# A change to a kernel

A Trainium2 kernel in raw Bass. Each change is traced through the code before it is run; then its result is given, and at the end why.

## The inputs

From the reference program:

~~~python
D_MODEL = 1024
BATCH = 1
SEQ = 1024
DEPTH = 1
HEAD_DIM = 64
ATTN_WIDTH = 3 * D_MODEL // 4
N_ATTN_HEADS = ATTN_WIDTH // HEAD_DIM
CONV_WIDTH = D_MODEL - ATTN_WIDTH
MIX_WIDTH = ATTN_WIDTH + CONV_WIDTH
IN_WIDTH = 4 * ATTN_WIDTH + 4 * CONV_WIDTH
CONV_K = 3
DILATED_PATTERNS = ((128, 1), (512, 4), (2048, 16))
BLOCK = 128
ROPE_THETA = 10000.0
NORM_EPS = 1e-6
N_MEM = 256
EPS = 1e-6
MLSTM_HEADS = 4
MLSTM_HEAD_DIM = D_MODEL // MLSTM_HEADS
MLSTM_DIM = MLSTM_HEADS * MLSTM_HEAD_DIM
MLSTM_CHUNK = 128
CONV_WIDTH_2 = 4
SGU_GROUPS = 8
SGU_GROUP_DIM = D_MODEL // SGU_GROUPS
SGU_DIM = SGU_GROUPS * SGU_GROUP_DIM
SGU_CHUNK = 128
N_BRANCH = 2
IN_WIDTHS = (2 * MLSTM_DIM, MLSTM_DIM, MLSTM_DIM, MLSTM_HEADS, MLSTM_HEADS, SGU_DIM, SGU_DIM, N_BRANCH * D_MODEL)
IN_DIM = sum(IN_WIDTHS)
SPLIT_POINTS = tuple(int(s) for s in np.cumsum(IN_WIDTHS)[:-1])
XATTN_HEADS = 4
XATTN_HEAD_DIM = D_MODEL // XATTN_HEADS
XATTN_DIM = XATTN_HEADS * XATTN_HEAD_DIM
def setup_inputs(seed=0):
    out = dict(first_inputs(seed))
    for name, value in second_inputs(seed + 1).items():
        if name != "x":
            out[name + "_2"] = value
    return out
def setup_inputs(seed=0):
    import zlib
    import numpy as np
    out = dict(_drawn_inputs(seed))
    spreads = {}
    factors = {'norm_post_g': 4.059,
     'norm_mix_g_2': 3.753,
     'b_gate_2': 8.0,
     'conv_b_2': 49.031,
     'mh_norm_g_2': 6.629,
     'sgu_norm_g_2': 8.0,
     'b_s_2': 5.117,
     'norm_x_g_2': 8.0,
     'norm_mem_g_2': 8.0,
     'norm_moe_g_2': 3.042,
     'b_rg_2': 34.19,
     'b_re_2': 19.67,
     'norm_f_g_2': 7.917}
    for name, (base, spread) in spreads.items():
        noise = np.random.default_rng([zlib.crc32(name.encode()), seed]).standard_normal(out[name].shape)
        drawn = base * np.exp(spread * noise) if base else spread * noise
        out[name] = __import__('jax').numpy.asarray(drawn.astype(out[name].dtype))
    for name, factor in factors.items():
        out[name] = (out[name] * factor).astype(out[name].dtype)
    return out
~~~

## The kernel

This version passes the check below. Parts that the changes do not touch are left out, as marked.

~~~python
from contextlib import ExitStack
import numpy as np
import concourse.bass as bass
from concourse import mybir
F32 = mybir.dt.float32
F32R = mybir.dt.float32r
I32 = mybir.dt.int32
U32 = mybir.dt.uint32
ALU = mybir.AluOpType
ACT = mybir.ActivationFunctionType
AX = mybir.AxisListType.X
P = 128
D = 1024
S = 1024
KC = D // P
NT = S // P
# ... lines 17 to 24 left out
MH, MD, MV = 4, 256, 257
# ... lines 26 to 59 left out
class Tally:
    def __init__(self, nc, ctx, name):
        self.sem, self.n = ctx.enter_context(nc.semaphore(name)), 0
# ... lines 63 to 66 left out
class Core:
    def __init__(self, nc, io, ctx):
        self.nc, self.io, self.ctx, self.in_use = nc, io, ctx, []
        self.small = ctx.enter_context(nc.sbuf_tensor("const_small", [P, CONST_AT["cos"]], F32))
        self.const_in, self.const_rest = (ctx.enter_context(nc.semaphore(n)) for n in ("const_in", "const_rest"))
        self.dve_chain = Tally(nc, ctx, "dve_chain")
        self.act_chain = Tally(nc, ctx, "act_chain")
        self.pool_chain = Tally(nc, ctx, "pool_chain")
    def sem(self, name):
        self.in_use.append(self.nc.alloc_semaphore(name=name))
        return self.in_use[-1]
# ... lines 78 to 92 left out
class Split:
    def __init__(self, nc, stack, name, shape, side=None):
        self.hi = stack.enter_context(nc.sbuf_tensor(f"{name}_hi", shape, F32R, side=side))
        self.lo = stack.enter_context(nc.sbuf_tensor(f"{name}_lo", shape, F32R, side=side))
class Weights:
    def __init__(self, c, stack, tag, sources, groups, R=12, pre=KC, first=None, side=None):
        nc, tag = c.nc, f"{tag}_w"
        self.c, self.tag, self.sources, self.groups, self.R, self.pre = c, tag, sources, groups, R, pre
# ... lines 101 to 105 left out
        self.hi_done, self.lo_done = c.sem(f"{tag}_hi_done"), c.sem(f"{tag}_lo_done")
        self.chunk_used = c.sem(f"{tag}_chunk_used")
        self.done, self.freed = c.sem(f"{tag}_done"), c.sem(f"{tag}_freed")
        self.sems = self.raw_in + [self.hi_done, self.lo_done, self.chunk_used, self.done, self.freed]
# ... lines 110 to 114 left out
        self.last = {i: max((g for g, x in enumerate(groups) if x[0] == i), default=0) for i in range(len(sources))}
        self.n_chunks = KC * len(sources)
# ... lines 117 to 125 left out
        return self.lo1[:, slot, :] if slot < self.n_first else self.lo2[:, slot - self.n_first, :]
    def part(self, i0, i1):
# ... lines 128 to 134 stand in the diff
        for q in range(q0, 2 * len(self.sources) if q1 is None else q1):
            pieces, w = self.sources[q // 2]
            if q >= 2:
                sp.wait_ge(self.lo_done, 4 * (q - 1))
            at, k0 = 0, KC // 2 * (q % 2)
            for src in pieces:
                wide = src.shape[-1]
                sp.dma_start(self.half(q, w)[:, :, at:at + wide], src[:, k0:k0 + KC // 2, :]
                             ).then_inc(self.raw_in[q % 2], 16)
                at += wide
    def round_hi(self, engine, emit, n):
        w = self.sources[n // KC][1]
        q = n // (KC // 2)
        engine.wait_ge(self.raw_in[q % 2], self.landed[q])
        if n >= self.R:
            i, k = divmod(n - self.R, KC)
            if k == KC - 1:
                engine.wait_ge(self.done, self.last[i] + 1)
            else:
                engine.wait_ge(self.chunk_used, (KC - 1) * i + k + 1)
        emit(self.hi(n)[:, 0:w], self.half(q, w)[:, n % (KC // 2), :]).then_inc(self.hi_done, 1)
    def take_lo(self, engine, emit, n):
        w = self.sources[n // KC][1]
        engine.wait_ge(self.hi_done, n + 1)
        emit(self.lo(n)[:, 0:w], self.half(n // (KC // 2), w)[:, n % (KC // 2), :],
             self.hi(n)[:, 0:w].bitcast(F32), ALU.subtract).then_inc(self.lo_done, 1)
    def prepare(self, pool, n0=0, n1=None):
# ... lines 162 to 169 stand in the diff
            return
# ... lines 171 to 173 left out
        if g == 0:
            for n in range(self.pre, KC):
# ... lines 176 to 191 left out
class Banks:
    N = 4
    def __init__(self, c, stack, tag):
        self.c, self.tag = c, tag
        self.two = [stack.enter_context(c.nc.psum_tensor(f"{tag}_ps", [P, 2, BANK], F32)), None]
    def extend(self, stack):
        self.two[1] = stack.enter_context(self.c.nc.psum_tensor(f"{self.tag}_ps_rest", [P, 2, BANK], F32))
    def __call__(self, g):
        return self.two[g % 4 // 2][:, g % 2, :]
def run_ahead(pe, weights, hT, banks, steps):
    for g, k in steps:
        i, kind, a, w, t = weights.groups[g]
        if g == weights.first[i]:
            pe.wait_ge(weights.lo_done, KC * i + k + 1)
# ... lines 206 to 212 left out
def matmul_groups(pe, weights, hT, ps, n_banks, span=None, begun=0):
# ... lines 214 to 263 left out
    weights = Weights(c, stack, "p1", sources, groups, R=11, pre=0)
    weights.at = at
    return weights
class HeadBuffers:
    def __init__(self, c, stack):
        nc = c.nc
        with nc.sbuf_tensor("conv_z", [P, 4, S], F32) as self.conv_z:
            pass
        self.spare = stack.enter_context(nc.sbuf_tensor("att_first", [P, 3, S], F32R))
        self.logc = stack.enter_context(nc.sbuf_tensor("logc", [P, S], F32))[:, :]
        self.v_rows = stack.enter_context(nc.sbuf_tensor("att_v", [P, 2, 2 * BANK], F32R))
        self.v = self.v_rows[:, :, :].rearrange("p b (t d) -> p b t d", t=NT)
        self.q, self.k = [self.spare[:, 0, :], None], [self.spare[:, 1:3, :], None]
        self.logc_in = c.sem("logc_in")
        self.qk_in, self.v_in = [c.sem(f"att_qk_in{b}") for b in range(2)], [c.sem(f"att_v_in{b}") for b in range(2)]
# ... lines 279 to 281 left out
    def load_qk(self, engine, h, half, q_dram, k_dram):
        b, hp, at = h % 2, h // 2, slice(HD * (h % 2), HD * (h % 2) + HD)
        to = slice(HD * half, HD * half + HD)
        engine.dma_start(self.q[b][to, :].bitcast(F32), q_dram[half, hp, at, :]).then_inc(self.qk_in[b], 16)
        for part in range(2):
            engine.dma_start(self.k[b][to, part, :].bitcast(F32), k_dram[part, hp, at, :]).then_inc(self.qk_in[b], 16)
    def load_v(self, engine, h, v_dram):
        engine.dma_start(self.v[:, h % 2, :, :].bitcast(F32), v_dram[:, h * P:(h + 1) * P
                                                                     ].rearrange("(t p) d -> p t d", p=P)
                         ).then_inc(self.v_in[h % 2], 16)
def project_first(c, weights, hT, q_dram, k_dram, v_dram, mixT, heads):
# ... lines 293 to 297 left out
    NB, SLOTS = 4, 4
    n_xs, n_x, n_sq, n_gain = mixT[:, 0:2, :], mixT[:, 2:2 + SLOTS, :], mixT[:, 6, :], mixT[:, 7, :]
    with ExitStack() as s:
# ... lines 301 to 312 left out
        ps = s.enter_context(nc.psum_tensor("p1_ps", [P, NB, BANK], F32))
# ... lines 314 to 318 left out
        qk_out, v_out = [c.sem(f"qk_out{b}") for b in range(2)], [c.sem(f"v_out{b}") for b in range(2)]
# ... lines 320 to 394 left out
                def take_lo(g):
                    dve.wait_ge(rot_hi, g + 1)
                    if g >= 2:
                        dve.wait_ge(lo_out[g % 2], 32 * (g // 2))
                    nc.vector.tensor_tensor(qk_lo[:, g % 2, :, :], pt[:, g % 2, :].rearrange("p (j n) -> p j n", j=4),
                                            qk_hi[:, g % 2, :, :].bitcast(F32), ALU.subtract).then_inc(rot_lo, 1)
                def scale_rows(t):
                    dve.wait_ge(rms_ready, t + 1)
                    c.vstep(dve, nc.vector.reciprocal(ss[:, 2, t:t + 1], ss[:, 1, t:t + 1]))
                    if t == 0:
                        dve.wait_ge(g_in, 16)
                    if t >= 2:
                        dve.wait_ge(turned, t - 1)
                    nc.vector.scalar_tensor_tensor(n_xs[:, t % 2, :], n_x[:, t % SLOTS, :], ss[:, 2, t:t + 1], n_gain,
                                                   ALU.mult, ALU.mult).then_inc(scaled, 1)
# ... lines 410 to 559 left out
def attention(c, heads, q_dram, k_dram, v_dram, mixT, next_weights):
# ... lines 561 to 598 left out
    with ExitStack() as s:
# ... lines 600 to 613 left out
        logc_in, qk_in, v_in = heads.logc_in, heads.qk_in, heads.v_in
# ... lines 615 to 635 left out
        with nc.Block() as block:
# ... lines 637 to 738 left out
            def _(dve):
# ... lines 740 to 752 left out
                def take_lo(n):
                    g, j = group_of(n)
                    at = first_column(g, j)
                    dve.wait_ge(hi_kept, n + 1)
                    m = turn_at["block", n]
                    nc.vector.tensor_tensor(pT_lo[:, n % 4, at:], ps_t[:, m % 2, at:], pT_hi[:, n % 4, at:].bitcast(F32),
                                            ALU.subtract).then_inc(lo_kept, 1)
# ... lines 760 to 816 left out
def out_weights(c, stack, tag, w):
# ... lines 818 to 825 stand in the diff
        self.first_hi, self.first_lo = c.sem(f"{tag}_first_hi"), c.sem(f"{tag}_first_lo")
        self.sems = [self.done, self.rounded, self.rest, self.first_hi, self.first_lo]
    def multiply(self, pe, weights, cols):
        pe.wait_ge(self.first_lo, 1)
        for n in range(2):
            for k in range(KC):
                if k % 2 == 0:
                    pe.wait_ge(weights.lo_done, KC * n + k + 2)
                ins = products(pe, self.ps[:, n, :], (self.m_hi[:, 0, k, :], cols[:, k, 0:P]),
                               (weights.hi(KC * n + k), weights.lo(KC * n + k)), k == 0, k == KC - 1)
        ins.then_inc(self.done, 1)
def project_out(c, tag, weights, plain, cols, src, dst, gain, hT_lo=None, post_gain=None, next_weights=None, keep=None,
                router=None, early=None, ahead=None, begun=None):
    nc = c.nc
# ... lines 840 to 846 stand in the diff
        if post_gain is not None:
            pg = s.enter_context(nc.sbuf_tensor(f"{tag}_pg", [P, D], F32, side="right"))
        ss = s.enter_context(nc.sbuf_tensor(f"{tag}_ss", [P, 6, NT], F32, side="right"))
        eps = s.enter_context(nc.sbuf_tensor(f"{tag}_eps", [P, 1], F32, side="right"))
        if begun:
            second = s.enter_context(nc.psum_tensor(f"{tag}_ps_second", [P, 2, BANK], F32))
# ... lines 853 to 874 left out
        def rows(t):
# ... lines 876 to 878 left out
        with nc.Block() as block:
# ... lines 880 to 927 left out
            def _(pe):
# ... lines 929 to 962 left out
                if ahead:
                    banks, steps, at, tiles = ahead
# ... lines 965 to 1006 left out
            def _(dve):
                def take_lo(t):
                    dve.wait_ge(h_hi, t + 1)
                    nc.vector.tensor_tensor(tile(hT_lo, t), pt[:, :].rearrange("p (k n) -> p k n", k=KC),
                                            tile(cols, t).bitcast(F32), ALU.subtract).then_inc(h_lo, 1)
# ... lines 1012 to 1068 left out
SGU_PANELS, GATE_PANELS, QKV_PANELS = (0, 6), (6, 10), (10, 16)
def spatial_gate(c, weights, hT, ps, yb_dram, y_out):
    nc, io = c.nc, c.io
    groups = weights.groups
    span, halves, chunks = weights.part(*SGU_PANELS)
    per = len(span) // 3
    NB = 4
    yb_t = yb_dram.rearrange("(t p) d -> t p d", p=P)
    with ExitStack() as s:
# ... lines 1078 to 1092 left out
        with nc.Block() as block:
# ... lines 1094 to 1144 left out
                        nc.scalar.activation(ss[:, NT:], ss[:, 0:NT], ACT.Sqrt, scale=1.0 / D,
                                             bias=eps[:, :]).then_inc(rms_ready, 1)
# ... lines 1147 to 1152 stand in the diff
                dve.wait_ge(rms_ready, 1)
# ... lines 1154 to 1183 left out
def output_gate(c, weights, hT, ps, og_dram, y_out, out):
    nc, io = c.nc, c.io
    groups = weights.groups
    span, halves, chunks = weights.part(*GATE_PANELS)
    NB = 4
    og_t = og_dram.rearrange("(t p) d -> t p d", p=P)
    with ExitStack() as s:
        og = s.enter_context(nc.sbuf_tensor("og", [P, NT, D], F32))
# ... lines 1192 to 1196 left out
        with nc.Block() as block:
            @block.sync
            def _(sp):
# ... lines 1200 to 1202 left out
                for t in range(NT):
                    sp.wait_ge(gated, NT + t + 1)
                    sp.dma_start(og_t[t], og[:, t, :]).then_inc(out, 16)
# ... lines 1206 to 1232 left out
            def _(dve):
                dve.wait_ge(bias_in, 32)
                gates = 0
                for g in span:
# ... lines 1237 to 1246 left out
                    oo = og[:, t, n * BANK:(n + 1) * BANK]
                    c.vstep(dve, nc.vector.tensor_tensor(oo, oo, ga[:, g % NB, :], ALU.mult))
                    nc.vector.tensor_tensor(oo, oo, gain[:, n * BANK:(n + 1) * BANK], ALU.mult).then_inc(gated, 1)
R_I, R_F, R_B, R_A = range(4)
# ... lines 1251 to 1256 stand in the diff
        self.wide = stack.enter_context(c.nc.sbuf_tensor("ml_wide", [P, 2, 2 * MH * P], F32, side="right"))
        self.kept, self.landed = c.sem("ml_rows_kept"), [c.sem(f"ml_wide_in{b}") for b in range(2)]
    def rows(self, n):
        return self.wide[0:MH, n, :]
    def keep(self, engine):
        for n in range(2):
            engine.dma_start(self.dram[n], self.rows(n)).then_inc(self.kept, 16)
    def load(self, engine, t):
        for n in range(2):
            engine.dma_start(self.chunk(t, n), self.dram[n, :, t * P:(t + 1) * P].partition_broadcast(P)
                             ).then_inc(self.landed[t % 2], 16)
    def wait(self, engine, t):
# ... lines 1269 to 1275 stand in the diff
    span, halves, chunks_ = weights.part(*QKV_PANELS)
    NB, NSUB, TAPS = 4, 2 * D // P, 4
    g0 = span.start
    n_q, n_v = g0 + NT, g0 + NT + 2 * NSUB
    v_rows = v_dram.rearrange("(t p) d -> t p d", p=P)
    maxima, carry = wide_rows.rows(0), wide_rows.rows(1)
    with ExitStack() as s:
        rows = s.enter_context(nc.sbuf_tensor("ml_rows", [MH, 4, S], F32))
        m = s.enter_context(nc.sbuf_tensor("ml_m", [MH, NT + 1], F32))
# ... lines 1285 to 1291 stand in the diff
        wif_split = Split(nc, s, "w_if", [P, KC, 36])
# ... lines 1293 to 1296 left out
        small_in, if_in, wif_ready = c.sem("qkv_small_in"), c.sem("if_in"), c.sem("wif_ready")
        done, freed, if_done = weights.done, weights.freed, c.sem("if_done")
        pads, conv_ready, silu_done = c.sem("qk_pads"), c.sem("qk_conv_ready"), c.sem("qk_silu_done")
        qk_out, v_out = [c.sem(f"qk2_out{b}") for b in range(2)], [c.sem(f"v2_out{b}") for b in range(2)]
# ... lines 1301 to 1304 left out
        with nc.Block() as block:
# ... lines 1306 to 1313 stand in the diff
                    at = IF_AT + 4 * k
                    with nc.allow_non_contiguous_dma(reason="8 columns, once"):
# ... lines 1316 to 1352 left out
            def _(act):
                def silu(j):
# ... lines 1355 to 1358 left out
                    act.dma_start(qk_dram[j], y[:, j % 2, :]).then_inc(qk_out[j % 2], 16)
# ... lines 1360 to 1413 left out
            def _(dve):
# ... lines 1415 to 1425 left out
                nc.vector.tensor_scalar(rows[:, R_T, :], rows[:, R_T, :], 1.0, None, ALU.add).then_inc(absd, 1)
# ... lines 1427 to 1451 left out
                nc.vector.tensor_scalar(rows[:, R_FLOOR, :], rows[:, R_FLOOR, :], -1.0, None, ALU.mult).then_inc(diffs, 1)
                for j in range(NSUB):
                    dve.wait_ge(freed, n_q + 2 * (j + 1))
                    if j >= 2:
                        dve.wait_ge(qk_out[j % 2], 16 * (j // 2))
# ... lines 1457 to 1464 left out
                dve.wait_ge(turned, 1)
# ... lines 1466 to 1472 stand in the diff
    with ExitStack() as s:
# ... lines 1474 to 1482 stand in the diff
        den = s.enter_context(nc.sbuf_tensor("ml_den", [P, 2], F32))
        ss = s.enter_context(nc.sbuf_tensor("ml_ss", [P, 3, MH], F32))
        eps = s.enter_context(nc.sbuf_tensor("ml_eps", [P, 1], F32))
        og = s.enter_context(nc.sbuf_tensor("ml_og", [P, 2, D], F32))
        yb = s.enter_context(nc.sbuf_tensor("ml_yb", [P, D], F32))
        never = s.enter_context(nc.sbuf_tensor("ml_never", [P, P], F32))
        p_s = out.ps[:, 1, :].rearrange("p (h n) -> p h n", h=MH)
# ... lines 1490 to 1496 stand in the diff
        n_done, c_done, m_turned = c.sem("ml_n_done"), c.sem("ml_c_done"), c.sem("ml_m_turned")
        e_pre, e_exp, se_ready = c.sem("ml_e_pre"), c.sem("ml_e_exp"), c.sem("ml_se_ready")
        kn_ready, q_scaled = c.sem("ml_kn_ready"), c.sem("ml_q_scaled")
        h_ready, c_ready = c.sem("ml_h_ready"), c.sem("ml_c_ready")
        rstd_ready, rows_scaled = c.sem("ml_rstd_ready"), c.sem("ml_rows_scaled")
        rms_ready, m_ready, m_kept = c.sem("ml_rms"), c.sem("ml_m_ready"), c.sem("ml_m_kept")
# ... lines 1503 to 1539 stand in the diff
                for t in range(NT):
                    if t + 1 < NT:
# ... lines 1542 to 1544 left out
                        c.gstep(pool, nc.gpsimd.tensor_tensor(m, m, og[:, t % 2, :], ALU.mult))
                        pool.wait_ge(yb_in, 16 * (t + 1))
                        nc.gpsimd.tensor_tensor(m, m, yb[:, :], ALU.add).then_inc(m_ready, 1)
                        pool.wait_ge(m_ready, t + 1)
                        pool.dma_start(yb[:, :], yb_t[t + 1]).then_inc(yb_in, 16)
                    if t + 2 < NT:
                        pool.dma_start(og[:, t % 2, :], og_t[t + 2]).then_inc(og_in[t % 2], 16)
# ... lines 1552 to 1555 left out
            def _(pe):
                def scores(t):
                    if t >= 1:
                        pe.wait_ge(se_ready, t)
                    pe.wait_ge(qk_in[t % 3], 32 * (t // 3 + 1))
# ... lines 1561 to 1580 left out
                for t in range(NT):
# ... lines 1582 to 1586 left out
                    pe.wait_ge(q_scaled, t + 1)
                    pe.wait_ge(v_in[t % 2], 16 * (t // 2 + 1))
                    for h in range(MH):
# ... lines 1590 to 1596 stand in the diff
                            ins = pe.matmul(p_n[:, u % 2, 0:MV], qs[:, t % 2, 2 * h + k, :], st[:, h, k, :],
                                            start=False, stop=(k == 1))
                        ins.then_inc(n_done, 1)
                        pe.wait_ge(kn_ready, u + 1)
                        if u >= 1:
# ... lines 1602 to 1608 stand in the diff
                pe.wait_ge(se_ready, NT)
                out.multiply(pe, next_weights, out_cols)
# ... lines 1611 to 1613 left out
            def _(dve):
                def gaps(t):
                    wide_rows.wait(dve, t)
# ... lines 1617 to 1622 left out
                    ins.then_inc(e_pre, 1)
                def weigh(t):
                    dve.wait_ge(e_exp, t + 1)
                    dve.wait_ge(s_done, t + 1)
                    if t >= 2:
                        dve.wait_ge(n_done, MH * (t - 1))
                    nc.vector.scalar_tensor_tensor(se[:, t % 2, :, :], e[:, :, :], R, p_s[:, :, :], ALU.mult, ALU.mult
                                                   ).then_inc(se_ready, 1)
                def scale_queries(t):
                    wide_rows.wait(dve, t)
                    dve.wait_ge(qk_in[t % 3], 32 * (t // 3 + 1))
                    if t >= 2:
                        dve.wait_ge(n_done, MH * (t - 1))
                    nc.vector.tensor_tensor(qs[:, t % 2, :, :].rearrange("p (h k) n -> p h k n", k=2),
                                            qk(t)[:, 0:KC, :].rearrange("p (h k) n -> p h k n", k=2),
                                            wide_rows.chunk(t, 1).unsqueeze(2).to_broadcast([P, MH, 2, P]),
                                            ALU.mult).then_inc(q_scaled, 1)
                def head(t, h):
                    u = MH * t + h
                    dve.wait_ge(n_done, u + 1)
                    n = p_n[:, u % 2, :]
                    if u >= 1:
                        dve.wait_ge(h_ready, u)
                    c.vstep(dve, nc.vector.tensor_scalar(den[:, 0:1], n[:, MD:MV], -1.0, cols[:, t, C_FLOOR, h:h + 1],
                                                         ALU.mult, ALU.max))
                    c.vstep(dve, nc.vector.tensor_tensor(den[:, 0:1], n[:, MD:MV], den[:, 0:1], ALU.max))
                    c.vstep(dve, nc.vector.reciprocal(den[:, 1:2], den[:, 0:1]))
                    if t >= 2 and h == 0:
                        dve.wait_ge(m_turned, t - 1)
                    nc.vector.tensor_scalar(hh[:, t % 2, h * MD:(h + 1) * MD], n[:, 0:MD], den[:, 1:2], None, ALU.mult
                                            ).then_inc(h_ready, 1)
                    dve.wait_ge(c_done, u + 1)
                    sh = st[:, h, :, :]
                    nc.vector.scalar_tensor_tensor(sh, sh, decay[:, h, t:t + 1], p_c[:, :, 0:MV], ALU.mult, ALU.add
                                                   ).then_inc(c_ready, 1)
# ... lines 1658 to 1662 left out
                def mix_last():
# ... lines 1664 to 1667 left out
                    for h in range(MH):
                        m, at = hh[:, t % 2, h * MD:(h + 1) * MD], slice(h * MD, (h + 1) * MD)
                        ins = nc.vector.scalar_tensor_tensor(m, m, ss[:, 2, h:h + 1], og[:, t % 2, at], ALU.mult, ALU.mult)
                    c.vstep(dve, ins)
                    nc.vector.tensor_tensor(hh[:, t % 2, :], hh[:, t % 2, :], yb[:, :], ALU.add).then_inc(m_ready, 1)
                def out_low(t, signal):
                    sl = slice(t * P, (t + 1) * P)
# ... lines 1675 to 1681 stand in the diff
                gaps(0)
                weigh(0)
                scale_queries(0)
                for t in range(NT):
# ... lines 1686 to 1690 left out
                    if t == NT - 1:
                        dve.wait_ge(out.first_hi, 1)
# ... lines 1693 to 1701 stand in the diff
                invert_rms(NT - 1)
                mix_last()
            @block.scalar
            def _(act):
                def exps(t):
                    act.wait_ge(e_pre, t + 1)
                    nc.scalar.activation(e[:, :, :], e[:, :, :], ACT.Exp, scale=-1.0).then_inc(e_exp, 1)
                def keys(t):
# ... lines 1710 to 1712 left out
                    for h in range(MH):
                        nc.scalar.activation(kn[:, h * MD:(h + 1) * MD], p_t[:, h * MD:(h + 1) * MD],
                                             ACT.Copy, scale=cols[:, t, C_WS, h:h + 1]).then_inc(kn_ready, 1)
                def scale_rows(t):
                    act.wait_ge(rstd_ready, t + 1)
                    for h in range(MH):
                        rows = hh[:, t % 2, h * MD:(h + 1) * MD]
                        ins = nc.scalar.activation(rows, rows, ACT.Copy, scale=ss[:, 2, h:h + 1])
                    ins.then_inc(rows_scaled, 1)
                def keep_mixed(t):
                    act.wait_ge(m_turned, t + 1)
                    nc.scalar.activation(mT[:, :, t * P:(t + 1) * P], p_t[:, :].rearrange("p (k n) -> p k n", k=KC),
                                         ACT.Copy).then_inc(m_kept, 1)
                def out_high(t, signal):
# ... lines 1727 to 1746 stand in the diff
                            act.wait_ge(rms_ready, t)
                        c.astep(act, nc.scalar.activation(sq[:, :], hh[:, t % 2, h * MD:(h + 1) * MD], ACT.Square,
# ... lines 1749 to 1770 left out
def memory_projections(c, weights, hT, ps, q_dram, qT, kT, v):
# ... lines 1772 to 1775 left out
    NB, TM = 4, NMEM // P
    with ExitStack() as s:
# ... lines 1778 to 1791 left out
            return slice(t * P, (t + 1) * P)
# ... lines 1793 to 1799 stand in the diff
                    sp.dma_start(x[:, t, :], mem_t[t]).then_inc(x_in, 16)
                sp.dma_start(gain[:, :], io["norm_mem_g_2"].partition_broadcast(P)).then_inc(x_in, 16)
                weights.load(sp, 2)
# ... lines 1803 to 1849 left out
                        act.dma_start(q_dram[4 * panel + a // P, :, t * BANK:(t + 1) * BANK], out).then_inc(q_out[g % NB], 16)
# ... lines 1851 to 1856 stand in the diff
                    c.vstep(dve, nc.vector.reciprocal(ss[:, 2, t:t + 1], ss[:, 1, t:t + 1]))
# ... lines 1858 to 1863 left out
def memory_attention(c, qT, kT, v, oT, next_weights):
    nc = c.nc
    steps = [(h, half, t) for h in range(4) for half in range(2) for t in range(4)]
    N, R = len(steps), MD ** -0.5
# ... lines 1868 to 1871 left out
        ps = s.enter_context(nc.psum_tensor("xa_ps", [P, 3, BANK], F32))
# ... lines 1873 to 1967 left out
def route(c, expert_weights, pl, bias, gates, slot_token, slot_row, extra_expert, n_rest, xg):
    nc = c.nc
    NR = NG + NE
    with ExitStack() as s:
# ... lines 1972 to 1983 left out
        v1, v2, r = sb("v1", [P, NT]), sb("v2", [P, NT]), sb("r", [P, NT])
# ... lines 1985 to 1995 left out
        pre, expd, chosen, cleared = c.sem("rt_pre"), c.sem("rt_expd"), c.sem("rt_chosen"), c.sem("rt_cleared")
# ... lines 1997 to 2117 left out
    def __init__(self, c, extra_expert):
        self.c, self.extra_expert, KF = c, extra_expert, FF // P
        self.w1s, self.w3s, self.w2s = [None, None], [None, None], [None, None]
        self.w1_in, self.w3_in, self.w2_in = ([c.sem(f"ex_{n}_in{j}") for j in range(2)] for n in ("w1", "w3", "w2"))
        self.w1 = c.io["w1_2"].rearrange("e (p k) f -> e p (k f)", k=KC)
        self.w3 = c.io["w3_2"].rearrange("e (p k) f -> e p (k f)", k=KC)
        self.w2 = c.io["w2_2"].rearrange("e (p k) d -> e p (k d)", k=KF)
    def allocate(self, stack, j, up=False, down=False):
# ... lines 2126 to 2134 left out
    def load(self, sp, b, up_lo=None, down_lo=None, up=True, down=True):
        if b < NE:
            at = slice(b, b + 1)
        else:
            at = bass.ds(sp.value_load(self.extra_expert[0:1, b - NE:b - NE + 1], min_val=0, max_val=NE - 1), 1)
        j = b % 2
        if up:
            if b >= 2:
                sp.wait_ge(up_lo, 4 * (b - 2) + 2)
            sp.dma_start(self.w1s[j][:, :], self.w1[at].rearrange("e p n -> (e p) n")).then_inc(self.w1_in[j], 16)
            if b >= 2:
                sp.wait_ge(up_lo, 4 * (b - 2) + 4)
            sp.dma_start(self.w3s[j][:, :], self.w3[at].rearrange("e p n -> (e p) n")).then_inc(self.w3_in[j], 16)
        if down:
            if b >= 2:
                sp.wait_ge(down_lo, 2 * (b - 2) + 2)
            sp.dma_start(self.w2s[j][:, :], self.w2[at].rearrange("e p n -> (e p) n")).then_inc(self.w2_in[j], 16)
def experts(c, weights, xn, y_rows, slot_token, slot_row, n_rest, xg, x3, tail, gates, out, routing):
    nc = c.nc
    KF, HALF, RING, NB = FF // P, KC // 2 * FF, 4, NE + 1
# ... lines 2155 to 2179 left out
    with ExitStack() as s:
# ... lines 2181 to 2217 left out
        with nc.Block() as block:
# ... lines 2219 to 2223 left out
                def load(i):
                    e = sp.value_load(weights.extra_expert[0:1, bass.ds(i + 1, 1)], min_val=0, max_val=NE - 1)
                    sp.wait_ge(r_free, i + 1)
                    for m, w in (("w1", weights.w1), ("w3", weights.w3), ("w2", weights.w2)):
                        sp.dma_start(raws[m][0][:, :], w[bass.ds(e, 1)].rearrange("e p n -> (e p) n")).then_inc(r_w_in, 16)
# ... lines 2229 to 2410 left out
            def _(dve):
                route_dve(dve)
                def take_lo(n):
                    m, b, half = pieces[n]
                    dve.wait_ge(hi_done, n + 1)
                    nc.vector.tensor_tensor(w_lo[:, n % RING, :], raw_half(n), w_hi[:, n % RING, :].bitcast(F32),
                                            ALU.subtract).then_inc(down_lo if m == "w2" else up_lo, 1)
# ... lines 2418 to 2504 left out
class Halves:
    def __init__(self, hi, lo):
        self.hi, self.lo = hi, lo
# ... lines 2508 to 2512 left out
def build(nc, io):
    def scratch(name, rows):
        return nc.dram_tensor(name, (rows, D), F32, kind="Internal").ap()
    x1, x2, x3, xn = (scratch(f"{n}_rows", S) for n in ("x1", "x2", "x3", "xn"))
    og, yb, y_rows = scratch("og_rows", S), scratch("yb_rows", S), scratch("y_rows", 2 * S)
    q1, k1, v1 = (nc.dram_tensor(n, shape, F32, kind="Internal").ap()
                  for n, shape in (("q1_columns", (2, AW // P, P, S)), ("k1_columns", (2, AW // P, P, S)),
                                   ("v1_rows", (S, 2 * AW))))
    qk2, v2 = (nc.dram_tensor(n, shape, F32, kind="Internal").ap()
               for n, shape in (("qk2_columns", (2 * D // P, P, S)), ("v2_rows", (S, D))))
    q3 = nc.dram_tensor("q3_columns", (KC, P, S), F32, kind="Internal").ap()
    with ExitStack() as ctx:
        c = Core(nc, io, ctx)
        def table(name, shape, dt=I32):
            return ctx.enter_context(nc.sbuf_tensor(name, shape, dt))
# ... lines 2528 to 2530 left out
        with ExitStack() as late:
            with ExitStack() as front:
                c.raw = front.enter_context(nc.sbuf_tensor("w_raw", [P, 2, KC // 2 * BANK], F32, side="right"))
                with nc.sbuf_tensor("plain_cols", [P, KC, S], F32, side="right") as plain:
                    pass
                cols = front.enter_context(nc.sbuf_tensor("split_cols", [P, KC, S], F32R, side="right"))
                with ExitStack() as left:
                    with ExitStack() as s:
                        with ExitStack() as s_heads:
                            heads = HeadBuffers(c, s_heads)
                            with ExitStack() as s1:
                                weights = first_weights(c, s1)
                                hT = Split(nc, s1, "hT", [P, KC, S])
# ... lines 2544 to 2546 left out
                        mixer = mixer_weights(c, left)
                        hT_lo = left.enter_context(nc.sbuf_tensor("h2T_lo", [P, KC, S], F32R))
                        banks = Banks(c, left, "mix")
                        steps = [(g, k) for g in range(2) for k in range(mixer.pre)]
                        project_out(c, "o1", weights, plain, cols, io["x"], x1, io["norm_mix_g_2"], hT_lo,
                                    post_gain=io["norm_post_g"], next_weights=mixer, ahead=(banks, steps, 9, 2))
                        banks.extend(left)
                    c.retire_semaphores(mixer.sems)
                    mixer.extend(left)
                    hT = Halves(cols, hT_lo)
                    yb_out, og_out = c.sem("sgu_y_out"), c.sem("og_out")
# ... lines 2558 to 2573 stand in the diff
                        project_out(c, "o2", weights, plain, cols, x1, x2, io["norm_x_g_2"], hT_lo, next_weights=memory,
                                    ahead=(banks, steps, 6, NT // 2), begun=begun)
                        banks.extend(left)
                    c.retire_semaphores(memory.sems)
                    memory.extend(left)
                    kT = front.enter_context(nc.sbuf_tensor("k3T", [P, KC, NMEM], F32, side="right"))
# ... lines 2580 to 2596 left out
def kernel(**inputs):
# ... lines 2598 to 2606 left out
    io = {n: nc.dram_tensor(n, a.shape, mybir.dt.from_np(a.dtype), kind="ExternalInput").ap() for n, a in arrays.items()}
    io["out"] = nc.dram_tensor("out", (S, D), F32, kind="ExternalOutput").ap()
# ... lines 2609 to 2611 left out
~~~

## The check

Each version is built for the chip and then run in the instruction-level simulator with its race detector on. The run must end, and the outputs must be finite and agree with the reference within bounds. A version can fail by a data race, a semaphore race, a deadlock, NaN or inf, wrong values, a read of memory that it has not written, or a refusal by the build. The simulator fills memory that was never written with NaN and refuses most reads of bytes that still belong to an earlier tile.

## Change 1, to the kernel above

~~~diff
--- before.py
+++ after.py
@@ -128,7 +128,7 @@
         end = min(i1 + 1, len(self.sources))
         g0 = self.first[i0]
         g1 = self.last[i1 - 1] + 1
-        return range(g0, g1), (2 * (i0 + 1), 2 * end), (self.pre if i0 == 0 else KC * (i0 + 1), KC * end)
+        return range(g0, g1), (2 * (i0 + 1), 2 * end), (KC if i0 == 0 else KC * (i0 + 1), KC * end)
     def half(self, q, w):
         return self.raw[:, q % 2, 0:KC // 2 * w].rearrange("p (k n) -> p k n", n=w)
     def load(self, sp, q0=0, q1=None):
@@ -162,8 +162,13 @@
         for n in range(n0, self.pre if n1 is None else n1):
             self.round_hi(pool, self.c.nc.gpsimd.tensor_copy, n)
             self.take_lo(pool, self.c.nc.gpsimd.tensor_tensor, n)
-    def take_los(self, pool, chunks=None):
-        for n in range(*(chunks or (self.pre, self.n_chunks))):
+    def take_first_los(self, dve):
+        for n in range(self.pre, KC):
+            self.take_lo(dve, self.c.nc.vector.tensor_tensor, n)
+    def take_los(self, pool, chunks):
+        if chunks[0] == KC:
+            pool.wait_ge(self.lo_done, KC)
+        for n in range(*chunks):
             self.take_lo(pool, self.c.nc.gpsimd.tensor_tensor, n)
     def before(self, act, g):
         if g >= len(self.groups):
@@ -818,8 +823,9 @@
     sources = [([by_chunks(w, n * BANK, (n + 1) * BANK)], BANK) for n in range(2)]
     return Weights(c, stack, tag, sources, [], R=2 * KC, pre=2 * KC, side="right")
 class OutStart:
-    def __init__(self, c, stack, tag, ps):
+    def __init__(self, c, stack, tag, ps, x):
         nc = c.nc
+        self.x = x
         self.m_hi = stack.enter_context(nc.sbuf_tensor(f"{tag}_m_hi", [P, 2, KC, P], F32R, side="right"))
         self.ps = ps
         self.done, self.rounded, self.rest = c.sem(f"{tag}_done"), c.sem(f"{tag}_rounded"), c.sem(f"{tag}_rest")
@@ -840,7 +846,7 @@
     src_t, dst_t = src.rearrange("(t p) d -> t p d", p=P), dst.rearrange("(t p) d -> t p d", p=P)
     with ExitStack() as s:
         m_hi = begun.m_hi if begun else s.enter_context(nc.sbuf_tensor(f"{tag}_m_hi", [P, 2, KC, P], F32R, side="right"))
-        x = s.enter_context(nc.sbuf_tensor(f"{tag}_x", [P, 2, D], F32, side="right"))
+        x = begun.x if begun else s.enter_context(nc.sbuf_tensor(f"{tag}_x", [P, 2, D], F32, side="right"))
         xs = s.enter_context(nc.sbuf_tensor(f"{tag}_xs", [P, D], F32, side="right"))
         junk = s.enter_context(nc.sbuf_tensor(f"{tag}_junk", [P, D], F32, side="right"))
         g = s.enter_context(nc.sbuf_tensor(f"{tag}_g", [P, D], F32, side="right"))
@@ -1147,6 +1153,7 @@
             @block.vector
             def _(dve):
                 nc.vector.memset(eps[:, :], EPS).then_inc(eps_ready, 1)
+                weights.take_first_los(dve)
                 dve.wait_ge(small_in, 64)
                 nc.vector.tensor_tensor(ws[:, :, :], ws[:, :, :], c.const("causal").unsqueeze(1).to_broadcast([P, 8, P]),
                                         ALU.mult).then_inc(ws_ready, 1)
@@ -1251,6 +1258,21 @@
 R_WS, R_T, R_FLOOR = R_I, R_A, R_B
 C_A, C_FLOOR, C_WS = range(3)
 NEVER = 1.0e4
+class FirstChunk:
+    def __init__(self, c, stack):
+        self.qk = stack.enter_context(c.nc.sbuf_tensor("ml_qk_first", [P, 2 * KC, P], F32, side="right"))
+        self.v = stack.enter_context(c.nc.sbuf_tensor("ml_v_first", [P, MH, MV], F32, side="right"))
+        self.qk_in, self.v_in = [c.sem(f"ml_qk_in{b}") for b in range(3)], [c.sem(f"ml_v_in{b}") for b in range(2)]
+    def columns(self):
+        return self.qk[:, :, :].rearrange("p (b j) n -> p b (j n)", b=2)
+    def load_qk(self, engine, qk_dram):
+        for j in (0, KC):
+            engine.dma_start(self.qk[:, j:j + KC, :], qk_dram[j:j + KC, :, 0:P].rearrange("j p n -> p j n")
+                             ).then_inc(self.qk_in[0], 16)
+    def load_v(self, engine, u, v_dram):
+        v = self.v if u % 2 == 0 else self.v_odd
+        engine.dma_start(v[:, :, 0:MD], v_dram[u * P:(u + 1) * P, :].rearrange("p (h d) -> p h d", h=MH)
+                         ).then_inc(self.v_in[u % 2], 16)
 class WideRows:
     def __init__(self, c, stack, dram):
         self.dram = dram
@@ -1269,7 +1291,7 @@
         engine.wait_ge(self.landed[t % 2], 32 * (t // 2 + 1))
     def chunk(self, t, n):
         return self.wide[:, t % 2, n * MH * P:(n + 1) * MH * P].rearrange("p (h n) -> p h n", h=MH)
-def project_qkv(c, weights, hT, ps, qk_dram, v_dram, wide_rows, cols, decay, og_out):
+def project_qkv(c, weights, hT, ps, qk_dram, v_dram, wide_rows, chunks, cols, decay, og_out):
     nc, io = c.nc, c.io
     w = io["w_in_2"]
     groups = weights.groups
@@ -1285,7 +1307,7 @@
         dec = s.enter_context(nc.sbuf_tensor("ml_decay", [MH, NT], F32))
         v_sb = s.enter_context(nc.sbuf_tensor("qkv_v", [P, 2, BANK], F32))
         z = s.enter_context(nc.sbuf_tensor("qk_z", [P, 2, S + 3], F32))
-        y = s.enter_context(nc.sbuf_tensor("qk_y", [P, 2, S], F32))
+        y = chunks.columns()
         cw = s.enter_context(nc.sbuf_tensor("qk_taps", [P, TAPS, NSUB], F32))
         cb = s.enter_context(nc.sbuf_tensor("qk_bias", [P, NSUB], F32))
         wif = s.enter_context(nc.sbuf_tensor("w_if", [P, KC, 36], F32))
@@ -1306,8 +1328,14 @@
             @block.sync
             def _(sp):
                 weights.load(sp, *halves)
+                for b in range(2):
+                    sp.wait_ge(v_out[b], 16 * (NT // 2 + 1))
+                    sp.wait_ge(qk_out[b], 16 * NSUB // 2)
+                chunks.load_qk(sp, qk_dram)
+                chunks.load_v(sp, 0, v_dram)
             @block.gpsimd
             def _(pool):
+                pool.wait_ge(og_out, 16 * NT)
                 nc.gpsimd.memset(wif[:, :, :], 0.0).then_inc(wif_ready, 1)
                 pool.wait_ge(wif_ready, 1)
                 for k in range(2):
@@ -1466,7 +1494,7 @@
                 nc.vector.tensor_copy(cols[:, :, C_A:C_FLOOR + 1, :], pc[:, :, C_A:C_FLOOR + 1, :])
                 nc.vector.tensor_scalar(cols[:, :, C_WS, :], pc[:, :, C_WS, :], MD ** -0.5, None, ALU.mult)
                 c.vstep(dve, nc.vector.tensor_copy(decay[:, :, :], pd[:, :, :]))
-def mlstm(c, qk_dram, v_dram, wide_rows, cols, decay, og_dram, yb_dram, mT, next_weights, out, out_cols):
+def mlstm(c, qk_dram, v_dram, wide_rows, chunks, cols, decay, og_dram, yb_dram, mT, next_weights, out, out_cols):
     nc, io = c.nc, c.io
     og_t, yb_t = og_dram.rearrange("(t p) d -> t p d", p=P), yb_dram.rearrange("(t p) d -> t p d", p=P)
     R = MD ** -0.5
@@ -1474,9 +1502,10 @@
         e = s.enter_context(nc.sbuf_tensor("ml_e", [P, MH, P], F32))
         se = s.enter_context(nc.sbuf_tensor("ml_se", [P, 2, MH, P], F32))
         st = s.enter_context(nc.sbuf_tensor("ml_state", [P, MH, 2, MV], F32))
-        two_chunks = s.enter_context(nc.sbuf_tensor("ml_qk", [P, 2, 2 * KC, P], F32))
+        second = s.enter_context(nc.sbuf_tensor("ml_qk", [P, 2 * KC, P], F32))
         qs = s.enter_context(nc.sbuf_tensor("ml_qs", [P, 2, KC, P], F32))
-        v = s.enter_context(nc.sbuf_tensor("ml_v", [P, 2, MH, MV], F32))
+        chunks.v_odd = s.enter_context(nc.sbuf_tensor("ml_v", [P, MH, MV], F32))
+        v = chunks.v, chunks.v_odd
         hh = s.enter_context(nc.sbuf_tensor("ml_hh", [P, 2, D], F32))
         kn = s.enter_context(nc.sbuf_tensor("ml_kn", [P, D], F32))
         sq = s.enter_context(nc.sbuf_tensor("ml_sq", [P, MD], F32))
@@ -1490,7 +1519,7 @@
         p_n = s.enter_context(nc.psum_tensor("ml_p_n", [P, 2, BANK], F32))
         p_t = s.enter_context(nc.psum_tensor("ml_p_t", [P, D], F32))
         p_c = s.enter_context(nc.psum_tensor("ml_p_c", [P, 2, BANK], F32))
-        qk_in, v_in = [c.sem(f"ml_qk_in{b}") for b in range(3)], [c.sem(f"ml_v_in{b}") for b in range(2)]
+        qk_in, v_in = chunks.qk_in, chunks.v_in
         og_in, yb_in = [c.sem(f"ml_og_in{b}") for b in range(2)], c.sem("ml_yb_in")
         start = c.sem("ml_start")
         s_done, k_turned = c.sem("ml_s_done"), c.sem("ml_k_turned")
@@ -1503,37 +1532,36 @@
         def qk(t):
             if t % 3 == 2:
                 return out.m_hi[:, :, :, :].bitcast(F32).rearrange("p a k n -> p (a k) n")
-            return two_chunks[:, t % 3, :, :]
+            return second[:, :, :] if t % 3 else chunks.qk[:, :, :]
         def load_chunk(engine, t, j0, j1):
             engine.dma_start(qk(t)[:, j0:j1, :], qk_dram[j0:j1, :, t * P:(t + 1) * P].rearrange("j p n -> p j n")
                              ).then_inc(qk_in[t % 3], 16)
         with nc.Block() as block:
             @block.sync
             def _(sp):
-                for t in range(NT + 1):
+                for t in range(1, NT + 1):
                     if t < NT:
                         if t >= 3:
                             sp.wait_ge(c_done, MH * (t - 2))
+                        load_chunk(sp, t, KC, 2 * KC)
                         load_chunk(sp, t, 0, KC)
-                        if t > 0:
-                            load_chunk(sp, t, KC, 2 * KC)
-                        if t >= 2:
-                            sp.wait_ge(e_pre, t - 1)
-                            sp.wait_ge(q_scaled, t - 1)
-                            wide_rows.load(sp, t)
-                    if t == 2:
-                        next_weights.load(sp, 0, 2)
-                    if t == NT - 1:
-                        next_weights.load(sp, 2)
                     u = t - 1
-                    if u >= 0:
+                    if u >= 1:
                         if u >= 2:
                             sp.wait_ge(c_done, MH * (u - 1))
-                        sp.dma_start(v[:, u % 2, :, 0:MD], v_dram[u * P:(u + 1) * P, :].rearrange("p (h d) -> p h d", h=MH)
-                                     ).then_inc(v_in[u % 2], 16)
+                        chunks.load_v(sp, u, v_dram)
+                    if 2 <= t < NT:
+                        sp.wait_ge(e_pre, t - 1)
+                        sp.wait_ge(q_scaled, t - 1)
+                        wide_rows.load(sp, t)
+                    if t == 3:
+                        next_weights.load(sp, 0, 2)
+                    if t == NT:
+                        next_weights.load(sp, 2)
             @block.gpsimd
             def _(pool):
                 ready = 0
+                pool.wait_ge(n_done, 1)
                 for t in range(2):
                     pool.dma_start(og[:, t, :], og_t[t]).then_inc(og_in[t], 16)
                 pool.dma_start(yb[:, :], yb_t[0]).then_inc(yb_in, 16)
@@ -1590,7 +1618,7 @@
                         u = MH * t + h
                         if u >= 2:
                             pe.wait_ge(h_ready, u - 1)
-                        pe.matmul(p_n[:, u % 2, 0:MV], se[:, t % 2, h, :], v[:, t % 2, h, :], start=True, stop=False)
+                        pe.matmul(p_n[:, u % 2, 0:MV], se[:, t % 2, h, :], v[t % 2][:, h, :], start=True, stop=False)
                         if t >= 1:
                             pe.wait_ge(c_ready, u - MH + 1)
                         for k in range(2):
@@ -1602,7 +1630,7 @@
                             pe.wait_ge(c_ready, u)
                         for k in range(2):
                             ins = pe.matmul(p_c[:, k, 0:MV], kn[:, (2 * h + k) * P:(2 * h + k + 1) * P],
-                                            v[:, t % 2, h, :], start=True, stop=True)
+                                            v[t % 2][:, h, :], start=True, stop=True)
                         ins.then_inc(c_done, 1)
                     if t >= 1:
                         turn_mixed(t - 1, t + 1)
@@ -1675,7 +1703,8 @@
                     nc.vector.tensor_tensor(out_cols[:, :, sl], mT[:, :, sl], out.m_hi[:, t, :, :].bitcast(F32),
                                             ALU.subtract).then_inc(signal, 1)
                 nc.vector.memset(eps[:, :], EPS)
-                nc.vector.memset(v[:, :, :, MD:MV], 1.0)
+                for b in range(2):
+                    nc.vector.memset(v[b][:, :, MD:MV], 1.0)
                 nc.vector.tensor_scalar(never[:, :], c.const("causal"), 1.0, -NEVER, ALU.subtract, ALU.mult)
                 nc.vector.memset(st[:, :, :, :], 0.0).then_inc(start, 1)
                 dve.wait_ge(start, 1)
@@ -1693,9 +1722,9 @@
                         out_low(0, out.first_lo)
                     head(t, 0)
                     head(t, 1)
+                    head(t, 2)
                     if t + 1 < NT:
                         weigh(t + 1)
-                    head(t, 2)
                     head(t, 3)
                 dve.wait_ge(out.rounded, 1)
                 out_low(1, out.rest)
@@ -1727,20 +1756,18 @@
                     act.wait_ge(m_kept, t + 1)
                     act.wait_ge(c_done, MH * (NT - 2))
                     nc.scalar.activation(out.m_hi[:, t, :, :], mT[:, :, t * P:(t + 1) * P], ACT.Copy).then_inc(signal, 1)
-                load_chunk(act, 0, KC, 2 * KC)
                 act.wait_ge(start, 1)
                 exps(0)
                 keys(0)
                 for t in range(NT):
                     if t >= 1:
                         keys(t)
+                        scale_rows(t - 1)
                     if t + 1 < NT:
                         exps(t + 1)
                     if t == NT - 2:
                         out_high(0, out.first_hi)
                         out_high(1, out.rounded)
-                    if t >= 1:
-                        scale_rows(t - 1)
                     for h in range(MH):
                         act.wait_ge(h_ready, MH * t + h + 1)
                         if h == 0 and t >= 1:
@@ -1793,7 +1820,7 @@
         with nc.Block() as block:
             @block.gpsimd
             def _(pool):
-                weights.take_los(pool)
+                weights.take_los(pool, (KC, weights.n_chunks))
             @block.sync
             def _(sp):
                 for t in range(TM):
@@ -1851,6 +1878,7 @@
             @block.vector
             def _(dve):
                 nc.vector.memset(eps[:, :], EPS).then_inc(eps_ready, 1)
+                weights.take_first_los(dve)
                 dve.wait_ge(x_in, 16 * (TM + 1))
                 for t in range(TM):
                     dve.wait_ge(rms_ready, t + 1)
@@ -2558,16 +2586,17 @@
                     spatial_gate(c, mixer, hT, banks, yb, yb_out)
                     output_gate(c, mixer, hT, banks, og, yb_out, og_out)
                     rows = front.enter_context(ExitStack())
+                    chunks = FirstChunk(c, rows)
                     wide_rows = WideRows(c, rows, nc.dram_tensor("wide_rows", (2, MH, S), F32, kind="Internal").ap())
                     ml_cols = rows.enter_context(nc.sbuf_tensor("ml_cols", [P, NT, 3, MH], F32, side="right"))
                     decay = rows.enter_context(nc.sbuf_tensor("ml_decays", [P, MH, NT], F32, side="right"))
-                    project_qkv(c, mixer, hT, banks, qk2, v2, wide_rows, ml_cols, decay, og_out)
+                    project_qkv(c, mixer, hT, banks, qk2, v2, wide_rows, chunks, ml_cols, decay, og_out)
                 with ExitStack() as left:
                     with rows, ExitStack() as s:
                         weights = out_weights(c, s, "o2", io["w_out_2"])
                         banks = Banks(c, left, "xp")
-                        begun = OutStart(c, s, "o2", banks.two[0])
-                        mlstm(c, qk2, v2, wide_rows, ml_cols, decay, og, yb, plain, weights, begun, cols)
+                        begun = OutStart(c, s, "o2", banks.two[0], chunks.columns())
+                        mlstm(c, qk2, v2, wide_rows, chunks, ml_cols, decay, og, yb, plain, weights, begun, cols)
                         memory = memory_weights(c, left)
                         hT_lo = left.enter_context(nc.sbuf_tensor("h3T_lo", [P, KC, S], F32R))
                         steps = [(g, k) for g in range(2) for k in range(memory.pre)]
~~~

### Trace

1. Hunks in order.
 - `part`, `take_first_los`, `take_los`: low halves of chunks `pre..KC` move from GpSimd to VectorE; `lo_done`.
 - `OutStart.x`, `project_out`: `x` becomes a view of the first-chunk buffer.
 - `spatial_gate`: VectorE calls `take_first_los`.
 - `FirstChunk`: `qk` [128,16,128], `v` [128,4,257] on the right side, with `qk_in`, `v_in`.
 - `project_qkv`: `y` is a view of `qk`; sync waits on `v_out`, `qk_out`, then loads chunk 0; GpSimd waits on `og_out`.
 - `mlstm`: `ml_qk` and `ml_v` halve; the sync loop starts at 1; weight loads come one trip later; GpSimd waits on `n_done`; `v[t % 2]`; two memsets; `head(t, 2)` precedes `weigh(t + 1)`; `scale_rows` precedes `exps`; ScalarE's load goes.
 - `memory_projections`: the same low-half move.
 - `build`: `chunks` is passed through.

2. Can two engines meet one `lo_done` wait in mixed order? `prepare` (chunks 0..pre-1) belongs to the preceding phase. In the new phase VectorE does `range(self.pre, KC)`, each after `hi_done >= n + 1`. GpSimd begins with `pool.wait_ge(self.lo_done, KC)`, so chunk 8 is counted only after eight increments. Sync's `4 * (q - 1)` thresholds for q=2 and q=3 are 4 and 8, so the raw halves stay held until their low halves have been taken. For panels starting at 6 and 10, `chunks[0]` is 56 and 88, and the extra wait is skipped. Closed.

3. Can VectorE block at `take_first_los`? The `eps` memset, which ScalarE may need, comes first. The high halves come from ScalarE's `before(0)`, where n=pre..7 lies below R=12, so no `chunk_used` wait applies. Its call position is left out; no printed line makes it depend on later VectorE work. Operands are SBUF fp32 and F32R, as in the existing VectorE `take_lo`. Closed on printed lines.

4. Is `y` legal as a view? `p (b j) n -> p b (j n)` with b=2 gives 2 by 1024 contiguous fp32, equal to the old [128,2,1024]. Sync may overwrite it only after the stores have read it. `qk_out[b]` is awaited at `16 * NSUB // 2` = 128; NSUB=16 gives eight stores per parity, 8*16=128. This is the full count, which the Trainium skill's DMA page equates with landed data. Both q and k columns are then in DRAM and both `y` slots are free.

5. `v_out[b]` is awaited at `16 * (NT // 2 + 1)` = 80, not the full 128. Does that cover rows 0..127? The six panels hold 48 groups: 8 of v, then 2*NSUB=32 of q/k, then `n_v` starts the last 8 of v. Stores 0 and 8 carry the two halves of tile 0, both parity 0, first and fifth. The fifth brings 80. Could store 10 supply part of it? Store 10 reuses the `v_sb` slot of store 8, so its refill should wait for that store's 16; the refill line is left out. A two-slot buffer whose refill skipped that wait would already race. The partial threshold is therefore the exact one needed. `v_out[1]` is surplus.

6. Does the address shift expose `og`? `og` takes 32 KiB of the left side, and removing the 8 KiB `y` draws `cw`, `cb` and `wif` down towards about 28.7 KiB (16384 for `rows`, 4096 for `v_sb`, 8216 for `z`, plus small ones). Output stores may still be reading there. GpSimd now waits `og_out >= 128`, all eight stores, before the `wif` memset, and `wif_ready` orders its loads. The issuer of the tap and bias loads is left out.

7. First chunk in `mlstm`. `qk_in[0]` receives 2*16=32 from `load_qk`, and `scores(0)` waits `32 * (0 // 3 + 1)` = 32. `v_in[0]` receives 16, matching t=0. The ones column 256 is written by the two VectorE memsets; DMA writes only 0..255, so the bytes are disjoint. No retirement of semaphores stands between the two phases in `build`.

8. Sync trips. t=1: both halves of chunk 1 into `second`. t=2: chunk 2 into `m_hi`, `load_v(1)` into `v_odd`, then `e_pre >= 1`, `q_scaled >= 1` and the wide load. t=3: `c_done >= 4`, chunk 3 into `chunks.qk`, v of tile 2 behind `c_done >= 4`, then weights 0..1. Tile 0's reads of `chunks.qk` precede those four increments. t=7: `c_done >= 20`, `load_v(6)` with the same bound. t=8: `c_done >= 24`, `load_v(7)`, weights from q=2. Counts match the consumers: chunk 7 brings `qk_in[1]` to 96 = 32*3.

9. Could the later weight loads close a cycle with GpSimd's preparation? Weights 0..1 need tile 0 complete, `e_pre` 2 and `q_scaled` 2. `head` waits on `m_turned` only for t>=2, so an early preparation can block without stopping them. Weights 2..3 now need tile 5 complete, which through the tile-order `turn_mixed(3, 5)` needs `m_ready` of tile 3. If GpSimd asked for chunk 8 before mixing tile 3, a cycle would stand. The schedule with `ready` is in left-out lines; 16 chunks at two a trip would reach chunk 8 at t=4, after that mix. Undecided by printed lines, a residual risk.

10. GpSimd's `n_done >= 1` before the `og` and `yb` loads: the first increment needs `se_ready`, `q_scaled` and `v_in`, none fed by those loads. No cycle.

11. `head(t, 2)` before `weigh(t + 1)`: head 2 needs `n_done` 4t+3, for which TensorE needs `h_ready` 4t+1 from head 0 and this tile's `se`. `weigh(t + 1)` was already reached after head 1, so its `s_done` asks for nothing later. `e` is rewritten only by the next `gaps`, later on VectorE. Closed.

12. `scale_rows(t - 1)` before `exps(t + 1)`: it waits `rstd_ready >= t`. The printed tail of the VectorE loop holds no `invert_rms`, so it falls in the left-out lines ahead of `head(t, 0)`, and `weigh(t + 1)`, which needs `exps`, comes after. At t=6 `out_high` waits `c_done >= 24`, tile 5 complete, already possible by then. No cycle shows.

13. `begun.x` in `project_out` has the old shape, and the last use of `chunks.qk` is tile 6 in the preceding block; `rows` remains open around the call. Space grows by 4112 bytes per partition for the v buffer in `project_qkv` and the output phase; no total can be formed.

14. The riskiest new access is the chunk-0 load into the buffer that was `y`; `qk_out[b] >= 128` closes it, and `v_out[0] >= 80` closes its v partner. What remains is the preparation schedule and the 4112 bytes, neither showing a fault in the printed lines. The forecast is a pass, with deadlock the leading alternative.

Verdict before the run: it passes the check (chance of passing: 75 in 100).

### Result

The version passed the check. It also gave the right result on a Trainium2 chip.

## Why change 1 passed

A near version failed with a data race:

~~~text
RaceCondition: Single-core race (core 0)
WRITE(w_if) without proper synchronization with prior op READ(og) that updates og_out to 128, but this WRITE only waited on og_out >= 0 since its last clear or decrement (576 increments before that are not counted). The prior op is SDMA packets on HWDGE queue of SP (qSPDynamicHW) engines 0,1,2,3,4,5,6,7,8,9,10,11,12,13,14,15 (#187 on engine 0).
Prior Instruction I-9373 :  SP DMACopy wait:S[og_gated]>=16 out=[dt.float32@og_rows_set+917504:[[1024, 128], [1, 1024]]] in=[dt.float32@og_set+7168:[[8192, 128], [1, 1024]]] queue=qSPDynamicHW mode=Copy oob_is_err=True cce_op=AluOpType.bypass single_packet=False ant_dge_precooked=True  update:S[og_out]+=16
[cut]
~~~

From that version to this one:

~~~diff
--- before.py
+++ after.py
@@ -1336,4 +1336,5 @@
             @block.gpsimd
             def _(pool):
+                pool.wait_ge(og_out, 16 * NT)
                 nc.gpsimd.memset(wif[:, :, :], 0.0).then_inc(wif_ready, 1)
                 pool.wait_ge(wif_ready, 1)
~~~

The change moves `y` off the left side into `chunks.columns()`, and everything allocated after it drops 8192 bytes. In bytes per partition, `rows` 16384, `m` 36, `dec` 32, `v_sb` 4096, `z` 8216, `cw` 256 and `cb` 64 put `wif` at 29084, if `og` and `rows` start together and nothing pads. `og` was 32768 bytes, so `wif` (1152 bytes) lies inside its last row, bytes 28672 to 32767. In the kernel before the change, `y` pushed `wif` to 37276, past `og`.

The message agrees: the reader is I-9373, which stores `og_set+7168` fp32, byte 28672, row 7, and WRITE(`w_if`) had waited only `og_out >= 0`. I-9373 itself waited on `og_gated`, which orders the compute before the store, not the store before a later write.

The differing line, `pool.wait_ge(og_out, 16 * NT)`, waits for 128, the full count of eight stores of 16, before the memset; the `wif` loads follow through `wif_ready`.

The rule: a compute write into SBUF that a store issued from sync may still be reading needs a wait that shows the store complete, as its full completion count does. The message shows the missing order; the Trainium skill's DMA page says only the full count means landed. No chip result is shown for the version without the wait.

The trace in hindsight. The deciding step is 6: it saw that removing `y` lowers `wif` into `og` and closed it with the 128 wait, which the near run confirms. One number there is off: "about 28.7 KiB" should be 28.1 KiB for `cw` (28764 bytes) and 28.4 KiB for `wif` (29084). Step 14 ranked the chunk-0 load as riskiest; the near run failed at `wif` instead. Step 11's "rewritten only by the next `gaps`" leaves out ScalarE's `exps`, which also writes `e` in place; it first waits on `e_pre`, which `gaps` increments, so the step's conclusion stands.

Steps 3, 5, 6, 9 and 12 rested partly on left-out lines: the call of `before(0)`, the `v_sb` refill, the issuer of the `cw` and `cb` loads, the GpSimd preparation schedule (a guess of two chunks a trip) and the place of `invert_rms`. The pass settles that the cycle doubted in step 9 does not occur and that the 4112 added bytes fit.

To carry over. When a change removes or moves a stack-allocated SBUF buffer, recompute where the buffers allocated after it land, and check that the first write to each is ordered after any DMA store still reading those bytes from the preceding phase, as here by a wait for its full completion count.
